# A change to a kernel

A Trainium2 kernel in Tile for eight cores. Each change is traced through the code before it is run; then its result is given, and at the end why.

## The inputs

From the reference program:

~~~python
D_MODEL = 2048
BATCH = 1
SEQ = 256
DEPTH = 1
HEAD_DIM = 128
A_HEADS = 4
A_WIDTH = A_HEADS * HEAD_DIM
A_BLOCK = 256
A_TOPK = 3
A_QCHUNK = 32
RPE_BUCKETS = 32
RPE_MAX_DIST = 128
B_HEADS = 4
B_DK = 128
B_DV = 256
B_KWIDTH = B_HEADS * B_DK
B_VWIDTH = B_HEADS * B_DV
B_LOWRANK = 16
B_GATE_NORM = 16.0
B_CHUNK = 64
C_GROUPS = 4
C_GROUP_DIM = 128
C_WIDTH = C_GROUPS * C_GROUP_DIM
C_CHUNK = 128
N_BRANCH = 3
D_FF = 4 * D_MODEL
EPS = 1e-6
NEG_INF = -1e30
IN_WIDTHS = (A_WIDTH, A_WIDTH, A_WIDTH, B_KWIDTH, B_KWIDTH, B_VWIDTH, B_VWIDTH, B_LOWRANK, C_WIDTH, C_WIDTH, D_MODEL, D_MODEL, D_MODEL)
IN_WIDTH = sum(IN_WIDTHS)
kernel_name = "hybrid_moba_gla_gmlp_block"
_first_inputs = setup_float32
_narrow_inputs = setup_float32
~~~

The reference program's inputs, by name, type and shape, before any split over the cores:

~~~text
x: bfloat16 [1, 256, 2048]
rpe_table: bfloat16 [32, 4]
norm1_g: bfloat16 [1, 2048]
w_in: bfloat16 [1, 2048, 11792]
q_norm_g: bfloat16 [1, 128]
k_norm_g: bfloat16 [1, 128]
gla_lr_w: bfloat16 [1, 16, 512]
gla_lr_b: bfloat16 [1, 512]
gla_out_g: bfloat16 [1, 256]
sg_ln_g: bfloat16 [1, 512]
sg_ln_b: bfloat16 [1, 512]
sg_w: bfloat16 [1, 4, 128, 128]
sg_b: bfloat16 [1, 4, 128]
w_br_a: bfloat16 [1, 512, 2048]
w_br_b: bfloat16 [1, 1024, 2048]
w_br_c: bfloat16 [1, 512, 2048]
w_o: bfloat16 [1, 2048, 2048]
norm2_g: bfloat16 [1, 2048]
w_ff1: bfloat16 [1, 2048, 8192]
w_ff2: bfloat16 [1, 8192, 2048]
~~~

## The kernel

This version passes the check below. Parts that the changes do not touch are left out, as marked.

~~~python
import contextlib
import math
import numpy as np
import concourse.bass as bass
from concourse import mybir
BF = mybir.dt.bfloat16
F32 = mybir.dt.float32
ACT = mybir.ActivationFunctionType
OP = mybir.AluOpType
AX = mybir.AxisListType
EPS = 1e-6
NEG = -1e30
GROUP = [list(range(8))]
C8 = ("core_a", "core_b", "hbm")
def input_shard_spec():
    return {
        "w_br_a": (None, None, C8),
        "w_br_b": (None, None, C8),
        "w_br_c": (None, None, C8),
        "w_o": (None, None, C8),
        "norm2_g": (None, C8),
        "w_ff1": (None, None, C8),
        "w_ff2": (None, None, C8),
    }
# ... lines 25 to 32 left out
    basis = np.zeros((33, 512), np.float32)
    valid = dist >= 0
    basis[bucket[valid], j[valid]] = 1.0
    basis[32, ~valid] = NEG
    return basis
def kernel(tc, ins, outs):
    nc = tc.nc
    out = outs[0][0]
    pid = nc.partition_id()
    w_in = ins["w_in"][0].rearrange("(k p) c -> p k c", p=128)
    c_basis = nc.inline_tensor(_bias_basis(), name="c_basis")
    scr = nc.dram_tensor("bias_scr", [2, 128, 512], BF)
    DEP = mybir.DependencyInfo(mybir.DependencyClass.Sync, mybir.DependencyReason.DATA)
    chain = []
    holds = []
    def load(dst, src):
        d = nc.sync.dma_start(out=dst, in_=src)
        for w in holds:
            tc.add_manual_dep(d.ins, w, DEP, reason="load behind exchange")
        holds.clear()
        if len(chain) >= 4:
            tc.add_manual_dep(d.ins, chain[-4], DEP, reason="bounded loads in flight")
        chain.append(d.ins.name)
    with contextlib.ExitStack() as st:
        st.enter_context(tc.manual_schedule(engines={mybir.EngineType.SP, mybir.EngineType.PE, mybir.EngineType.Activation, mybir.EngineType.DVE}))
        K = st.enter_context(tc.sbuf_pool(name="keep", bufs=1))
        PG = st.enter_context(tc.psum_pool(name="pg", bufs=2))
        PT = st.enter_context(tc.psum_pool(name="pt", bufs=2))
        PM = st.enter_context(tc.psum_pool(name="pm", bufs=4))
        def mmt(w=512):
            return PM.tile([128, 512], F32, name="mm")
        def gt_():
            return PG.tile([128, 512], F32, name="gg")
        def trt():
            return PT.tile([128, 8, 128], BF, name="tr")
        wbr = K.tile([128, 16, 256], BF, name="wbr")
        wo = K.tile([128, 16, 256], BF, name="wo")
        w1 = K.tile([128, 16, 1024], BF, name="w1")
        w2 = K.tile([128, 64, 256], BF, name="w2")
        gth = K.tile([128, 6, 256], BF, name="gth")
        ypay = K.tile([128, 512], BF, name="ypay")
        yall = K.tile([128, 8, 512], BF, name="yall")
        mpay = K.tile([128, 512], BF, name="mpay")
        mall = [K.tile([128, 8, 256], BF, name=f"mall{j}") for j in range(2)]
        hpay = K.tile([128, 512], BF, name="hpay")
        hall = [K.tile([128, 8, 256], BF, name=f"hall{j}") for j in range(2)]
        xo = K.tile([128, 2, 256], BF, name="xo")
        xoT = K.tile([128, 2, 256], F32, name="xoT")
        g2 = K.tile([128, 2], F32, name="g2")
        g2h = K.tile([128, 2], F32, name="g2h")
        hrow = K.tile([128, 2, 256], F32, name="hrow")
        ssq = K.tile([128, 2], F32, name="ssq")
# ... lines 85 to 87 left out
        def load_w1(q):
            for b in range(4):
                load(w1[:, 4 * b:4 * b + 4, q * 256:(q + 1) * 256], w1v[:, 4 * b:4 * b + 4, q * 256:(q + 1) * 256])
        def load_w2(q):
            for b in range(4):
                rr = slice(4 * (b // 2), 4 * (b // 2) + 4)
                load(w2s[:, rr, q, b % 2], w2v[:, rr, q, b % 2])
        ident = K.tile([128, 128], BF, name="ident")
        g2b = K.tile([128, 2], BF, name="g2b")
        identf = K.tile([128, 128], F32, name="identf")
        warm = K.tile([128, 512], BF, name="warm")
        nc.vector.memset(warm[:], 0.0)
        wps = PG.tile([128, 512], F32, name="gg")
        for _ in range(3):
            nc.tensor.matmul(wps[:], lhsT=warm[:, 0:128], rhs=warm[:], start=True, stop=True)
        mhalf = K.tile([128, 2], F32, name="mhalf")
        nc.vector.memset(mhalf[:], -0.5)
        def rsq(ap):
            nc.gpsimd.tensor_tensor(out=ap, in0=ap, in1=mhalf[:, 0:ap.shape[1]], op=OP.pow)
        ones = K.tile([128, 128], F32, name="ones")
        nc.gpsimd.memset(ones[:], 1.0)
        nc.gpsimd.affine_select(out=identf[:], in_=ones[:], pattern=[[-1, 128]], compare_op=OP.is_equal, fill=0.0, base=0, channel_multiplier=1)
        nc.vector.tensor_copy(ident[:], identf[:])
        with tc.collective(replica_groups=GROUP, shared_outs=[yall[:]] + [m[:] for m in mall] + [m[:] for m in hall], sems=5) as cc:
            def post(E, gate_half):
                inc = cc.remote_dma_broadcast_einops(yall[:], ypay[:], remote_sem=cc.sems[0], repeat="R p f -> S p R f")
                cc.wait_inc(cc.sems[0], inc, acquire=[yall[:]])
                chain.clear()
                for b in range(4):
                    load(wo[:, 4 * b:4 * b + 4], ins["w_o"][0].rearrange("(k p) c -> p k c", p=128)[:, 4 * b:4 * b + 4])
                def ya(i, t):
                    return yall[:, 1 + 4 * (i // 2), (i % 2) * 256 + t * 128:(i % 2) * 256 + t * 128 + 128]
                def yb_(i, t):
                    return yall[:, 2 * (i // 2), (i % 2) * 256 + t * 128:(i % 2) * 256 + t * 128 + 128]
                def yc(g, t):
                    return yall[:, 3 + 4 * t, g * 128:(g + 1) * 128]
                with tc.sbuf_pool(name="mid", bufs=1) as M:
                    def merge(t):
                        acc = None
                        for gi, src, base, n in ((0, ya, 0, 4), (2, yc, 12, 4), (1, yb_, 4, 8)):
                            ps = mmt()
                            for j in range(2):
                                for k in range(n):
                                    nc.tensor.matmul(ps[:, j * 128:(j + 1) * 128], lhsT=wbr[:, base + k, j * 128:(j + 1) * 128], rhs=src(k, t), start=(k == 0), stop=(k == n - 1))
                            m = M.tile([128, 256], F32, name=f"m{gi}", bufs=2)
                            nc.vector.scalar_tensor_tensor(out=m[:], in0=gth[:, gi * 2 + t, :], scalar=1.0, in1=ps[:, 0:256], op0=OP.add, op1=OP.mult)
                            if acc is not None:
                                dst = mpay[:, t * 256:(t + 1) * 256] if gi == 1 else m[:]
                                last = nc.vector.tensor_tensor(out=dst, in0=acc[:], in1=m[:], op=OP.add)
                            acc = m
                        inc = cc.remote_dma_broadcast_einops(mall[t][:], mpay[:, t * 256:(t + 1) * 256], remote_sem=cc.sems[1 + t], repeat="R p f -> S p R f")
                        cc.wait_inc(cc.sems[1 + t], inc, acquire=[mall[t][:]])
                        return last
                    def project(t):
                        ps = mmt()
                        for j in range(2):
                            for k in range(16):
                                nc.tensor.matmul(ps[:, j * 128:(j + 1) * 128], lhsT=wo[:, k, j * 128:(j + 1) * 128], rhs=mall[t][:, k // 2, (k % 2) * 128:(k % 2) * 128 + 128], start=(k == 0), stop=(k == 15))
                        for j in range(2):
                            last = nc.vector.scalar_tensor_tensor(out=hpay[:, t * 256 + j * 128:t * 256 + (j + 1) * 128], in0=ps[:, j * 128:(j + 1) * 128], scalar=g2h[:, j:j + 1], in1=xoT[:, j, t * 128:(t + 1) * 128], op0=OP.mult, op1=OP.add)
                        inc = cc.remote_dma_broadcast_einops(hall[t][:], hpay[:, t * 256:(t + 1) * 256], remote_sem=cc.sems[3 + t], repeat="R p f -> S p R f")
                        cc.wait_inc(cc.sems[3 + t], inc, acquire=[hall[t][:]])
                        return last
                    def rows(t):
                        ps = mmt()
                        for k in range(16):
                            nc.tensor.matmul(ps[:, 0:256], lhsT=mall[t][:, k // 2, (k % 2) * 128:(k % 2) * 128 + 128], rhs=wo[:, k, :], start=(k == 0), stop=(k == 15))
                        nc.vector.scalar_tensor_tensor(out=hrow[:, t, :], in0=ps[:, 0:256], scalar=0.5, in1=xo[:, t, :], op0=OP.mult, op1=OP.add)
                        hj = M.tile([128, 256], F32, name="hj")
                        nc.scalar.activation(out=hj[:], in_=hrow[:, t, :], func=ACT.Square, accum_out=ssq[:, t:t + 1])
                    gate_half(1, 0)
                    merge(0)
                    gate_half(1, 1)
                    nc.vector.tensor_copy(g2[:], g2b[:])
                    nc.vector.tensor_scalar(out=g2h[:], in0=g2[:], scalar1=0.5, scalar2=None, op0=OP.mult)
                    pt = trt()
                    for i in range(2):
                        for j in range(2):
                            nc.tensor.transpose(pt[:, j * 2 + i, :], xo[:, i, j * 128:(j + 1) * 128], ident[:])
                    for j in range(2):
                        nc.vector.tensor_scalar(out=xoT[:, j, :], in0=pt[:, j * 2:j * 2 + 2, :].rearrange("p a b -> p (a b)"), scalar1=g2[:, j:j + 1], scalar2=None, op0=OP.mult)
                    m1 = merge(1)
                    load_w1(0)
# ... lines 171 to 179 left out
            with tc.sbuf_pool(name="early", bufs=1) as E:
                xT = E.tile([128, 16, 256], BF, name="xT")
                wbuf = E.tile([128, 16, 1024], BF, name="wbuf")
                wg = E.tile([128, 3, 16, 256], BF, name="wg")
                rstd = E.tile([128, 2], F32, name="rstd")
                rbc = E.tile([128, 256], F32, name="rbc")
                ss4 = E.tile([128, 2, 2], F32, name="ss4")
                rb = E.tile([128, 2, 128], F32, name="rb")
                g1r = E.tile([16, 128], BF, name="g1r")
                g1T = E.tile([128, 16], F32, name="g1T")
# ... lines 190 to 195 left out
                def front():
                    nc.scalar.preload_act_table_set("exp_and_others")
                    gp = trt()
                    nc.tensor.transpose(gp[:, 0, 0:16], g1r[:], ident[0:16, 0:16])
                    nc.vector.tensor_copy(g1T[:], gp[:, 0, 0:16])
                    def sq(h, i):
                        nc.scalar.activation(out=w2[:, 60:64, :].rearrange("p a b -> p (a b)"), in_=x[:, i, h * 1024:(h + 1) * 1024], func=ACT.Square, accum_out=ss4[:, i, h:h + 1])
                    for c in range(8):
                        if c % 2 == 0:
                            ps = trt()[:, 0:4, :]
                        else:
                            ps = PG.tile([128, 8, 128], BF, name="gg")[:, 0:4, :]
                        for kk in range(2):
                            for i in range(2):
                                nc.tensor.transpose(ps[:, kk * 2 + i, :], x[:, i, (2 * c + kk) * 128:(2 * c + kk + 1) * 128], ident[:])
                        nc.vector.tensor_tensor(out=xT[:, 2 * c:2 * c + 2, :], in0=ps.rearrange("p (k i) t -> p k (i t)", i=2), in1=g1T[:, 2 * c:2 * c + 2].rearrange("p (k o) -> p k o", o=1).to_broadcast([128, 2, 256]), op=OP.mult)
                        if c == 3:
                            sq(0, 0)
                            sq(0, 1)
                    sq(1, 0)
                    sq(1, 1)
                    nc.vector.tensor_tensor(out=rstd[:], in0=ss4[:, :, 0], in1=ss4[:, :, 1], op=OP.add)
                    nc.vector.tensor_scalar(out=rstd[:], in0=rstd[:], scalar1=1.0 / 2048, scalar2=EPS, op0=OP.mult, op1=OP.add)
                    rsq(rstd[:])
                    nc.vector.tensor_copy(rb[:], rstd[:].rearrange("p (i o) -> p i o", o=1).to_broadcast([128, 2, 128]))
                front()
                wps = gt_()
                for _ in range(3):
                    nc.tensor.matmul(wps[:], lhsT=warm[:, 0:128], rhs=warm[:], start=True, stop=True)
                def make_rbc():
                    psr = mmt()
                    for i in range(2):
                        nc.tensor.matmul(psr[:, i * 128:(i + 1) * 128], lhsT=rb[:, i, :], rhs=identf[:], start=True, stop=True)
                    nc.vector.tensor_copy(rbc[:], psr[:, 0:256])
                def load_gates():
                    for gi in (0, 2, 1):
                        off = 5648 + 2048 * gi
                        for b in range(4):
                            load(wg[:, gi, 4 * b:4 * b + 4], w_in[:, 4 * b:4 * b + 4, bass.ds(pid * 256 + off, 256)])
                    load_wbr()
                    nc.sync.dma_start(out=xo[:], in_=xv[:, :, bass.ds(pid * 256, 256)])
                    nc.sync.dma_start(out=g2b[:], in_=ins["norm2_g"][0, :].rearrange("(j p) -> p j", p=128))
                def gate_full(gi, j):
                    ps = gt_()
                    for k in range(16):
                        nc.tensor.matmul(ps[:, 0:256], lhsT=wg[:, gi, k, j * 128:(j + 1) * 128], rhs=xT[:, k, :], start=(k == 0), stop=(k == 15))
                        if k < 15:
                            yield
                    gl = E.tile([128, 256], F32, name="gl", bufs=2)
                    nc.vector.tensor_tensor(out=gl[:], in0=ps[:, 0:256], in1=rbc[:], op=OP.mult)
                    nc.scalar.activation(out=gth[:, gi * 2:gi * 2 + 2, j * 128:(j + 1) * 128], in_=gl[:].rearrange("p (t c) -> p t c", t=2), func=ACT.Tanh, scale=0.5)
                    yield
                def gate_half(gi, t):
                    ps = gt_()
                    ts = slice(t * 128, (t + 1) * 128)
                    for j in range(2):
                        for k in range(16):
                            nc.tensor.matmul(ps[:, j * 128:(j + 1) * 128], lhsT=wg[:, gi, k, j * 128:(j + 1) * 128], rhs=xT[:, k, ts], start=(k == 0), stop=(k == 15))
                    gl = E.tile([128, 256], F32, name="gl", bufs=2)
                    nc.vector.tensor_tensor(out=gl[:].rearrange("p (j t) -> p j t", j=2), in0=ps[:, 0:256].rearrange("p (j t) -> p j t", j=2), in1=rbc[:, ts].rearrange("p (o t) -> p o t", o=1).to_broadcast([128, 2, 128]), op=OP.mult)
                    nc.scalar.activation(out=gth[:, gi * 2 + t, :], in_=gl[:], func=ACT.Tanh, scale=0.5)
                def gate_seq():
                    for gi in (0, 2):
                        for j in range(2):
                            yield from gate_full(gi, j)
                fill = []
                def pump(n=10 ** 6):
                    for _ in range(n):
                        if next(fill[0], 1) == 1:
                            break
                def start_gates():
                    fill[:] = [gate_seq()]
                def load_wbr():
                    for n, base, cnt in (("w_br_a", 0, 4), ("w_br_c", 12, 4), ("w_br_b", 4, 8)):
                        for b in range(cnt // 4):
                            load(wbr[:, base + 4 * b:base + 4 * b + 4], ins[n][0].rearrange("(k p) c -> p k c", p=128)[:, 4 * b:4 * b + 4])
                def arm_b(A):
                    chain.clear()
# ... lines 274 to 276 left out
                    lrw = A.tile([16, 128], BF, name="lrw")
                    lrb16 = A.tile([128, 1], BF, name="lrb16")
                    ong = A.tile([128, 256], BF, name="ong")
# ... lines 280 to 290 left out
                    gm = A.tile([128, 2, 64], F32, name="gm")
                    nc.gpsimd.affine_select(out=gm[:].rearrange("p a b -> p (a b)"), in_=ones[:], pattern=[[1, 128]], compare_op=OP.is_ge, fill=0.0, base=0, channel_multiplier=-1)
                    nc.gpsimd.affine_select(out=gm[:, 1, :], in_=gm[:, 1, :], pattern=[[0, 64]], compare_op=OP.is_ge, fill=0.0, base=-64, channel_multiplier=1)
                    gmi = A.tile([128, 128], mybir.dt.uint32, name="gmi")
                    nc.gpsimd.tensor_copy(gmi[:], gm[:].rearrange("p a b -> p (a b)"))
                    rmask = A.tile([128, 4, 64], F32, name="rmask")
                    nc.gpsimd.memset(rmask[:], 1.0)
                    nc.gpsimd.memset(rmask[:, :, 0:1], 0.0)
                    qz = A.tile([128, 3, 128], BF, name="qz")
                    nc.gpsimd.memset(qz[:], 0.0)
                    a_sb = A.tile([128, 2, 128], BF, name="a_sb")
                    nc.gpsimd.memset(a_sb[:], 0.0)
                    lrb = A.tile([128, 1], F32, name="lrb")
                    hr = A.tile([128, 2], F32, name="hr")
# ... lines 305 to 308 left out
                    lrs = A.tile([128, 2, 16], BF, name="lrs")
                    v = A.tile([128, 2, 256], BF, name="v")
                    for i in range(2):
                        nc.vector.tensor_scalar(out=lrs[:, i, :], in0=pvl[i][:, 256:272], scalar1=rstd[:, i:i + 1], scalar2=None, op0=OP.mult)
                    make_rbc()
                    pk = mmt()
                    def k_mm(k0, k1):
                        for k in range(k0, k1):
                            nc.tensor.matmul(pk[:, 0:256], lhsT=wk[:, k, :], rhs=xT[:, k, :], start=(k == 0), stop=(k == 15))
                    k_mm(0, 4)
                    plt = trt()
                    for i in range(2):
                        nc.tensor.transpose(plt[0:16, i, :], lrs[:, i, :], ident[:])
                    lrT = A.tile([16, 2, 128], BF, name="lrT")
                    nc.vector.tensor_copy(lrT[:], plt[0:16, 0:2, :])
                    nc.vector.tensor_copy(lrb[:], lrb16[:])
                    for i in range(2):
                        nc.scalar.activation(out=v[:, i, :], in_=pvl[i][:, 0:256], func=ACT.Copy, scale=rstd[:, i:i + 1])
                    k_mm(4, 8)
                    pz = mmt()
                    nc.tensor.matmul(pz[:, 0:256], lhsT=lrw[:], rhs=lrT[:].rearrange("p a b -> p (a b)"), start=True, stop=True)
                    k_mm(8, 16)
                    az = A.tile([128, 256], F32, name="az")
                    mz = A.tile([128, 256], F32, name="mz")
                    nc.scalar.activation(out=az[:], in_=pz[:, 0:256], func=ACT.Abs, bias=lrb[:])
                    nc.vector.tensor_scalar(out=mz[:], in0=pz[:, 0:256], scalar1=lrb[:], scalar2=0.0, op0=OP.add, op1=OP.min)
                    nc.scalar.activation(out=az[:], in_=az[:], func=ACT.Exp, scale=-1.0)
                    nc.scalar.activation(out=az[:], in_=az[:], func=ACT.Ln, bias=1.0)
                    nc.vector.tensor_tensor(out=mz[:], in0=mz[:], in1=az[:], op=OP.subtract)
                    bc = A.tile([128, 256], F32, name="bc")
                    nc.vector.tensor_tensor_scan(out=bc[:], data0=rmask[:].rearrange("p a b -> p (a b)"), data1=mz[:], initial=0.0, op0=OP.mult, op1=OP.add)
                    ep = A.tile([128, 256], F32, name="ep")
                    en = A.tile([128, 256], F32, name="en")
                    ed = A.tile([128, 256], F32, name="ed")
                    epr = A.tile([128, 256], F32, name="epr")
# ... lines 344 to 349 left out
                    kinv = A.tile([128, 256], BF, name="kinv")
                    kend = A.tile([128, 256], BF, name="kend")
                    qd = A.tile([128, 256], BF, name="qd")
# ... lines 353 to 365 left out
                    rs = A.tile([128, 2, 256], F32, name="rs")
                    rl = A.tile([128, 2, 256], F32, name="rl")
                    nc.vector.tensor_scalar(out=hr[:], in0=rstd[:], scalar1=0.5, scalar2=None, op0=OP.mult)
                    def r_mm(i, k0, k1):
                        for k in range(k0, k1):
                            nc.tensor.matmul(pr[i][:, 0:256], lhsT=xT[:, k, i * 128:(i + 1) * 128], rhs=wr[:, k, :], start=(k == 0), stop=(k == 15))
                    def r_ev(i):
                        nc.scalar.activation(out=rs[:, i, :], in_=pr[i][:, 0:256], func=ACT.Tanh, scale=hr[:, i:i + 1])
                        nc.vector.scalar_tensor_tensor(out=rl[:, i, :], in0=pr[i][:, 0:256], scalar=hr[:, i:i + 1], in1=ong[:], op0=OP.mult, op1=OP.mult)
                        nc.vector.scalar_tensor_tensor(out=rs[:, i, :], in0=rs[:, i, :], scalar=1.0, in1=rl[:, i, :], op0=OP.add, op1=OP.mult)
# ... lines 376 to 378 left out
                    kes = A.tile([128, 2, 128], BF, name="kes")
# ... lines 380 to 387 left out
                    S = [A.tile([128, 256], BF, name=f"S{c}") for c in range(3)]
# ... lines 389 to 399 left out
                    oss = A.tile([128, 2], F32, name="oss")
                    yb = A.tile([128, 2, 256], BF, name="yb")
# ... lines 402 to 415 left out
                    def y_ev(i):
                        r_ev(i)
                        nc.vector.scalar_tensor_tensor(out=yb[:, i, :], in0=po[i][:, 0:256], scalar=oss[:, i:i + 1], in1=rs[:, i, :], op0=OP.mult, op1=OP.mult)
# ... lines 419 to 421 left out
                    start_gates()
                    pt = trt()
                    for j in range(2):
                        nc.tensor.transpose(pt[:, j * 2, :], yb[:, 0, j * 128:(j + 1) * 128], ident[:])
                    pump(12)
                    for j in range(2):
                        nc.tensor.transpose(pt[:, j * 2 + 1, :], yb[:, 1, j * 128:(j + 1) * 128], ident[:])
                    nc.vector.tensor_copy(ypay[:], pt[:, 0:4, :].rearrange("p a b -> p (a b)"))
                    pump()
                def arm_a(A):
                    chain.clear()
                    a = pid // 4
                    wq, wk, wv = wbuf[:, :, 0:256], wbuf[:, :, 256:512], wbuf[:, :, 512:768]
                    tab = A.tile([33, 2], BF, name="tab")
                    nc.vector.memset(tab[:], 1.0)
                    basis = A.tile([33, 512], BF, name="basis")
                    qg16 = A.tile([128, 2], BF, name="qg16")
                    for w, off in ((wq, 0), (wk, 512), (wv, 1024)):
                        for b in range(4):
                            load(w[:, 4 * b:4 * b + 4, :], w_in[:, 4 * b:4 * b + 4, bass.ds(a * 256 + off, 256)])
                        if off == 0:
                            nc.sync.dma_start(out=tab[0:32, :], in_=ins["rpe_table"][:, bass.ds(a * 2, 2)])
                            nc.gpsimd.dma_start(out=basis[:], in_=c_basis[:, :])
                            nc.sync.dma_start(out=qg16[:, 0:1], in_=ins["q_norm_g"][0, :].rearrange("(p o) -> p o", o=1))
                            nc.sync.dma_start(out=qg16[:, 1:2], in_=ins["k_norm_g"][0, :].rearrange("(p o) -> p o", o=1))
                    load_gates()
                    def rows(w):
                        ps = [mmt() for _ in range(2)]
                        for k in range(16):
                            for i in range(2):
                                nc.tensor.matmul(ps[i][:, 0:256], lhsT=xT[:, k, i * 128:(i + 1) * 128], rhs=w[:, k, :], start=(k == 0), stop=(k == 15))
                        return ps
                    pq = rows(wq)
                    tabb = A.tile([33, 2, 128], BF, name="tabb")
                    nc.vector.tensor_copy(tabb[:], tab[:].rearrange("p (h o) -> p h o", o=1).to_broadcast([33, 2, 128]))
                    rrs = A.tile([128, 2, 512], BF, name="rrs")
                    for hh in range(2):
                        pb = gt_()
                        nc.tensor.matmul(pb[:], lhsT=tabb[:, hh, :], rhs=basis[:], start=True, stop=True)
                        nc.vector.tensor_copy(rrs[:, hh, :], pb[:])
                    nc.gpsimd.dma_start(out=scr[:, :, :].rearrange("h p j -> p h j"), in_=rrs[:])
                    bias = A.tile([128, 2, 2, 256], BF, name="bias")
                    for i in range(2):
                        n = 128 * (i + 1)
                        nc.gpsimd.dma_start(out=bias[:, i, :, 0:n], in_=bass.AP(tensor=scr, offset=255 - 128 * i, ap=[[511, 128], [128 * 512, 2], [1, n]]))
                    qkg = A.tile([128, 1], F32, name="qkg")
                    qgf = A.tile([128, 2], F32, name="qgf")
                    nc.vector.tensor_copy(qgf[:], qg16[:])
                    nc.vector.tensor_scalar(out=qkg[:], in0=qgf[:, 0:1], scalar1=qgf[:, 1:2], scalar2=128 ** -0.5, op0=OP.mult, op1=OP.mult)
                    r2 = A.tile([128, 2, 2], F32, name="r2")
                    r1 = A.tile([128, 2, 2], F32, name="r1")
                    r3 = rstd[:].rearrange("p (i o) -> p i o", o=1).to_broadcast([128, 2, 2])
                    nc.vector.tensor_copy(r1[:], r3)
                    nc.vector.scalar_tensor_tensor(out=r2[:], in0=r1[:], scalar=1.0 / 128, in1=r1[:], op0=OP.mult, op1=OP.mult)
                    qkT = A.tile([128, 2, 2, 256], BF, name="qkT")
                    qs = A.tile([128, 2, 2, 2], F32, name="qs")
                    mh4 = A.tile([128, 4], F32, name="mh4")
                    nc.gpsimd.memset(mh4[:], -0.5)
                    def norm(qi, pq):
                        s3 = qs[:, qi]
                        s4 = s3.rearrange("p i h -> p (i h)")
                        for i in range(2):
                            for hh in range(2):
                                qj = A.tile([128, 128], F32, name="qj", bufs=2)
# ... lines 486 to 490 left out
                        qn = A.tile([128, 2, 2, 128], BF, name="qn", bufs=2)
# ... lines 492 to 494 left out
                    def flip(qi, qn):
                        pt = trt()
                        for hh in range(2):
                            for i in range(2):
                                nc.tensor.transpose(pt[:, hh * 2 + i, :], qn[:, i, hh, :], ident[:])
                        src = pt[:, 0:4, :].rearrange("p (h i) t -> p h (i t)", h=2)
                        if qi == 0:
                            nc.vector.tensor_scalar(out=qkT[:, 0], in0=src, scalar1=qkg[:], scalar2=None, op0=OP.mult)
                        else:
                            nc.scalar.copy(qkT[:, 1], src)
                    qn = norm(0, pq)
                    pk = rows(wk)
                    flip(0, qn)
                    kn = norm(1, pk)
                    v = A.tile([128, 2, 256], BF, name="va")
                    pv = rows(wv)
                    flip(1, kn)
                    for i in range(2):
                        nc.scalar.activation(out=v[:, i, :], in_=pv[i][:, 0:256], func=ACT.Copy, scale=rstd[:, i:i + 1])
                    start_gates()
                    pT = A.tile([128, 2, 3, 128], BF, name="pT")
                    units = [(hh, i) for hh in range(2) for i in range(2)]
                    ps_ = {}
                    for hh, i in units:
                        n = 128 * (i + 1)
                        pc = mmt()
                        nc.tensor.matmul(pc[:, 0:n], lhsT=qkT[:, 0, hh, i * 128:(i + 1) * 128], rhs=qkT[:, 1, hh, 0:n], start=True, stop=True)
                        sc = A.tile([128, 256], F32, name="sc", bufs=2)
                        mx = A.tile([128, 2], F32, name="mx", bufs=4)
                        nc.vector.tensor_tensor(out=sc[:, 0:n], in0=pc[:, 0:n], in1=bias[:, i, hh, 0:n], op=OP.add)
                        nc.vector.tensor_reduce(out=mx[:, 0:1], in_=sc[:, 0:n], axis=AX.X, op=OP.max, negate=True)
                        p = A.tile([128, 256], BF, name="p", bufs=4)
                        nc.scalar.activation(out=p[:, 0:n], in_=sc[:, 0:n], func=ACT.Exp, bias=mx[:, 0:1], accum_out=mx[:, 1:2])
                        ps_[hh, i] = (p, mx, n)
                    make_rbc()
                    def soft(hh, i):
                        p, mx, n = ps_[hh, i]
                        nc.vector.reciprocal(out=mx[:, 1:2], in_=mx[:, 1:2])
                        nc.vector.tensor_scalar(out=p[:, 0:n], in0=p[:, 0:n], scalar1=mx[:, 1:2], scalar2=None, op0=OP.mult)
                    def flip_p(hh, i):
                        p, mx, n = ps_[hh, i]
                        pt = trt()
                        for b in range(i + 1):
                            nc.tensor.transpose(pt[:, b, :], p[:, b * 128:(b + 1) * 128], ident[:])
                        nc.vector.tensor_copy(pT[:, hh, i:2 * i + 1, :], pt[:, 0:i + 1, :])
                    def outp(hh):
                        py = mmt()
                        vs = slice(hh * 128, hh * 128 + 128)
                        nc.tensor.matmul(py[:, 0:128], lhsT=v[:, 0, vs], rhs=pT[:, hh, 0, :], start=True, stop=True)
                        nc.tensor.matmul(py[:, 128:256], lhsT=v[:, 0, vs], rhs=pT[:, hh, 1, :], start=True, stop=False)
                        nc.tensor.matmul(py[:, 128:256], lhsT=v[:, 1, vs], rhs=pT[:, hh, 2, :], start=False, stop=True)
                        nc.scalar.copy(ypay[:, hh * 256:(hh + 1) * 256], py[:, 0:256])
                    for hh in range(2):
                        for i in range(2):
                            soft(hh, i)
                            pump(10 if hh == 0 else 6)
                            flip_p(hh, i)
                        if hh == 1:
                            outp(0)
                    pump(4)
                    outp(1)
                    pump()
                def arm_c(A):
                    chain.clear()
                    half = pid // 4
                    wv, wu = wbuf[:, :, 0:512], wbuf[:, :, 512:1024]
                    lng = A.tile([128, 512], BF, name="lng")
                    lnb = A.tile([128, 512], BF, name="lnb")
                    sgb = A.tile([128, 512], BF, name="sgb")
                    sgw = A.tile([128, 4, 128], BF, name="sgw")
# ... lines 565 to 574 left out
                    xc = A.tile([128, 16, 128], BF, name="xc")
                    for b in range(4):
                        nc.vector.tensor_copy(xc[:, 4 * b:4 * b + 4], xT[:, 4 * b:4 * b + 4, bass.ds(half * 128, 128)])
                    rc = A.tile([128, 1], F32, name="rc")
                    nc.vector.tensor_copy(rc[:], rstd[:, bass.ds(half, 1)])
                    cm = A.tile([128, 128], F32, name="cm")
                    nc.gpsimd.affine_select(out=cm[:], in_=ones[:], pattern=[[1, 128]], compare_op=OP.is_ge, fill=0.0, base=0, channel_multiplier=-1)
                    cmi = A.tile([128, 128], mybir.dt.uint16, name="cmi")
                    nc.gpsimd.tensor_copy(cmi[:], cm[:])
                    wT = A.tile([128, 4, 128], BF, name="wT")
# ... lines 585 to 589 left out
                    rbcc = A.tile([128, 128], F32, name="rbcc")
# ... lines 591 to 596 left out
                    gv = A.tile([128, 512], F32, name="gv")
                    mu = A.tile([128, 4], F32, name="mu")
                    nc.scalar.activation(out=gv[:], in_=pv[:], func=ACT.Gelu_apprx_tanh, scale=rc[:], accum_out=mu[:, 0:1])
                    nc.vector.tensor_scalar(out=mu[:, 1:2], in0=mu[:, 0:1], scalar1=-1.0 / 512, scalar2=None, op0=OP.mult)
                    gj = A.tile([128, 512], F32, name="gj")
# ... lines 602 to 606 left out
                    vl = A.tile([128, 512], BF, name="vl")
# ... lines 608 to 613 left out
                    for g in range(4):
                        nc.tensor.matmul(pm[:, g * 128:(g + 1) * 128], lhsT=vl[:, g * 128:(g + 1) * 128], rhs=wT[:, g, :], start=True, stop=True)
                    ul = A.tile([128, 4, 128], F32, name="ul")
                    nc.vector.tensor_tensor(out=ul[:], in0=pu[:].rearrange("p (g t) -> p g t", g=4), in1=rbcc[:].rearrange("p (o t) -> p o t", o=1).to_broadcast([128, 4, 128]), op=OP.mult)
                    nc.scalar.activation(out=ul[:], in_=ul[:], func=ACT.Gelu_apprx_tanh)
                    mx = A.tile([128, 512], F32, name="mxc")
                    nc.vector.tensor_tensor(out=mx[:], in0=pm[:], in1=sgb[:], op=OP.add)
                    nc.vector.tensor_tensor(out=ypay[:], in0=mx[:], in1=ul[:].rearrange("p g t -> p (g t)"), op=OP.mult)
                    start_gates()
                    pump()
                with tc.If(pid % 4 == 3) as isc:
                    with tc.sbuf_pool(name="armc", bufs=1, reuse_waits="tile") as A:
                        arm_c(A)
                with isc.Else():
                    with tc.If(pid % 2 == 0) as isb:
                        with tc.sbuf_pool(name="armb", bufs=1, reuse_waits="tile") as A:
                            arm_b(A)
                    with isb.Else():
                        with tc.sbuf_pool(name="arma", bufs=1, reuse_waits="tile") as A:
                            arm_a(A)
                post(E, gate_half)
        with tc.sbuf_pool(name="late", bufs=1) as L:
            NP = 4
            apay = [L.tile([128, 516 if q == 0 else 512], BF, name=f"ap{q}") for q in range(NP)]
            aall = [L.tile([128, 8, 516 if q == 0 else 512], BF, name=f"aa{q}") for q in range(NP)]
            fpay = L.tile([128, 2, 256], BF, name="fpay")
            fall = [L.tile([128, 8, 256], BF, name=f"fall{i}") for i in range(2)]
            tot = L.tile([128, 2], F32, name="tot")
            with tc.collective(replica_groups=GROUP, shared_outs=[a[:] for a in aall] + [f[:] for f in fall], sems=NP + 2) as cc:
                nc.vector.tensor_copy(apay[0][:, 512:514], ssq[:])
                nc.vector.tensor_tensor(out=apay[0][:, 514:516], in0=ssq[:], in1=apay[0][:, 512:514], op=OP.subtract)
                def ffn1(q):
                    hh, t = q // 2, q % 2
                    for b in range(2):
# ... lines 648 to 652 left out
                        rl = L.tile([128, 256], F32, name="rl", bufs=2)
                        nc.scalar.activation(out=rl[:], in_=ps[:, 0:256], func=ACT.Relu)
                        last = nc.vector.tensor_tensor(out=apay[q][:, b * 256:(b + 1) * 256], in0=rl[:], in1=rl[:], op=OP.mult)
                    inc = cc.remote_dma_broadcast_einops(aall[q][:], apay[q][:], remote_sem=cc.sems[q], repeat="R p f -> S p R f")
                    cc.wait_inc(cc.sems[q], inc, acquire=[aall[q][:]])
                    return last
                for q in range(NP):
# ... lines 660 to 663 left out
                tot4 = L.tile([128, 4], F32, name="tot4")
# ... lines 665 to 670 left out
                for q in range(NP):
# ... lines 672 to 678 left out
                    inc = cc.remote_dma_broadcast_einops(fall[t][:], fpay[:, t, :], remote_sem=cc.sems[NP + t], repeat="R p f -> S p R f")
                    cc.wait_inc(cc.sems[NP + t], inc, acquire=[fall[t][:]])
                    nc.sync.dma_start(out=ov[t], in_=fall[t][:])
~~~

## The check

Each version is built for the chip and then run in the instruction-level simulator with its race detector on. The run must end, and the outputs must be finite and agree with the reference within bounds. A version can fail by a data race, a semaphore race, a deadlock, NaN or inf, wrong values, a read of memory that it has not written, or a refusal by the build. The simulator fills memory that was never written with NaN and refuses most reads of bytes that still belong to an earlier tile. Tile gives a tile its slot at its first write; tiles of one tag take their slots in the order in which the code first writes them, while other ready work may be reordered; a deadlock over slots is found when the kernel is built. The race detector takes semaphore waits and drains, with what follows from them, as order. Queue order serves between TensorE's matmuls and transposes, except in the row-tile case below; on another engine it does not order a compute instruction's write after an earlier compute instruction's read, whatever the distance. It also counts as data races, when nothing orders them, two engines on one PSUM bank and 32-partition quadrant, reads included; two matmuls from different row tiles of one tiling mode into one bank and quadrant; and two Pool instructions in which different Q7 cores both read or both write the same 16 partitions, the cores being counted from each operand's start partition. A wait on an engine's compute instruction covers its earlier compute instructions. Most reads of SBUF or PSUM bytes last written under another tensor's name are refused, padding included.

## Change 1, to the kernel above

~~~diff
--- before.py
+++ after.py
@@ -98,7 +98,7 @@
         warm = K.tile([128, 512], BF, name="warm")
         nc.vector.memset(warm[:], 0.0)
         wps = PG.tile([128, 512], F32, name="gg")
-        for _ in range(3):
+        for _ in range(5):
             nc.tensor.matmul(wps[:], lhsT=warm[:, 0:128], rhs=warm[:], start=True, stop=True)
         mhalf = K.tile([128, 2], F32, name="mhalf")
         nc.vector.memset(mhalf[:], -0.5)
@@ -109,9 +109,7 @@
         nc.gpsimd.affine_select(out=identf[:], in_=ones[:], pattern=[[-1, 128]], compare_op=OP.is_equal, fill=0.0, base=0, channel_multiplier=1)
         nc.vector.tensor_copy(ident[:], identf[:])
         with tc.collective(replica_groups=GROUP, shared_outs=[yall[:]] + [m[:] for m in mall] + [m[:] for m in hall], sems=5) as cc:
-            def post(E, gate_half):
-                inc = cc.remote_dma_broadcast_einops(yall[:], ypay[:], remote_sem=cc.sems[0], repeat="R p f -> S p R f")
-                cc.wait_inc(cc.sems[0], inc, acquire=[yall[:]])
+            def post(E, gate_full, gate_half):
                 chain.clear()
                 for b in range(4):
                     load(wo[:, 4 * b:4 * b + 4], ins["w_o"][0].rearrange("(k p) c -> p k c", p=128)[:, 4 * b:4 * b + 4])
@@ -155,6 +153,8 @@
                         nc.vector.scalar_tensor_tensor(out=hrow[:, t, :], in0=ps[:, 0:256], scalar=0.5, in1=xo[:, t, :], op0=OP.mult, op1=OP.add)
                         hj = M.tile([128, 256], F32, name="hj")
                         nc.scalar.activation(out=hj[:], in_=hrow[:, t, :], func=ACT.Square, accum_out=ssq[:, t:t + 1])
+                    for _ in gate_full(2, 1):
+                        pass
                     gate_half(1, 0)
                     merge(0)
                     gate_half(1, 1)
@@ -218,10 +218,15 @@
                     nc.vector.tensor_scalar(out=rstd[:], in0=rstd[:], scalar1=1.0 / 2048, scalar2=EPS, op0=OP.mult, op1=OP.add)
                     rsq(rstd[:])
                     nc.vector.tensor_copy(rb[:], rstd[:].rearrange("p (i o) -> p i o", o=1).to_broadcast([128, 2, 128]))
+                tab4 = E.tile([33, 4], BF, name="tab4")
+                basis = E.tile([33, 512], BF, name="basis")
+                nc.vector.memset(tab4[:], 1.0)
+                nc.scalar.dma_start(out=tab4[0:32, :], in_=ins["rpe_table"][:, :])
+                nc.gpsimd.dma_start(out=basis[:], in_=c_basis[:, :])
                 front()
                 wps = gt_()
                 for _ in range(3):
-                    nc.tensor.matmul(wps[:], lhsT=warm[:, 0:128], rhs=warm[:], start=True, stop=True)
+                    nc.tensor.matmul(wps[:, 0:256], lhsT=warm[:, 0:128], rhs=warm[:, 0:256], start=True, stop=True)
                 def make_rbc():
                     psr = mmt()
                     for i in range(2):
@@ -255,9 +260,11 @@
                     nc.vector.tensor_tensor(out=gl[:].rearrange("p (j t) -> p j t", j=2), in0=ps[:, 0:256].rearrange("p (j t) -> p j t", j=2), in1=rbc[:, ts].rearrange("p (o t) -> p o t", o=1).to_broadcast([128, 2, 128]), op=OP.mult)
                     nc.scalar.activation(out=gth[:, gi * 2 + t, :], in_=gl[:], func=ACT.Tanh, scale=0.5)
                 def gate_seq():
-                    for gi in (0, 2):
-                        for j in range(2):
-                            yield from gate_full(gi, j)
+                    for gi, j in ((0, 0), (0, 1), (2, 0)):
+                        yield from gate_full(gi, j)
+                def send_y():
+                    inc = cc.remote_dma_broadcast_einops(yall[:], ypay[:], remote_sem=cc.sems[0], repeat="R p f -> S p R f")
+                    cc.wait_inc(cc.sems[0], inc, acquire=[yall[:]])
                 fill = []
                 def pump(n=10 ** 6):
                     for _ in range(n):
@@ -310,12 +317,10 @@
                     v = A.tile([128, 2, 256], BF, name="v")
                     for i in range(2):
                         nc.vector.tensor_scalar(out=lrs[:, i, :], in0=pvl[i][:, 256:272], scalar1=rstd[:, i:i + 1], scalar2=None, op0=OP.mult)
-                    make_rbc()
                     pk = mmt()
                     def k_mm(k0, k1):
                         for k in range(k0, k1):
                             nc.tensor.matmul(pk[:, 0:256], lhsT=wk[:, k, :], rhs=xT[:, k, :], start=(k == 0), stop=(k == 15))
-                    k_mm(0, 4)
                     plt = trt()
                     for i in range(2):
                         nc.tensor.transpose(plt[0:16, i, :], lrs[:, i, :], ident[:])
@@ -324,10 +329,10 @@
                     nc.vector.tensor_copy(lrb[:], lrb16[:])
                     for i in range(2):
                         nc.scalar.activation(out=v[:, i, :], in_=pvl[i][:, 0:256], func=ACT.Copy, scale=rstd[:, i:i + 1])
-                    k_mm(4, 8)
+                    make_rbc()
                     pz = mmt()
                     nc.tensor.matmul(pz[:, 0:256], lhsT=lrw[:], rhs=lrT[:].rearrange("p a b -> p (a b)"), start=True, stop=True)
-                    k_mm(8, 16)
+                    k_mm(0, 16)
                     az = A.tile([128, 256], F32, name="az")
                     mz = A.tile([128, 256], F32, name="mz")
                     nc.scalar.activation(out=az[:], in_=pz[:, 0:256], func=ACT.Abs, bias=lrb[:])
@@ -427,21 +432,17 @@
                     for j in range(2):
                         nc.tensor.transpose(pt[:, j * 2 + 1, :], yb[:, 1, j * 128:(j + 1) * 128], ident[:])
                     nc.vector.tensor_copy(ypay[:], pt[:, 0:4, :].rearrange("p a b -> p (a b)"))
+                    send_y()
                     pump()
                 def arm_a(A):
                     chain.clear()
                     a = pid // 4
                     wq, wk, wv = wbuf[:, :, 0:256], wbuf[:, :, 256:512], wbuf[:, :, 512:768]
-                    tab = A.tile([33, 2], BF, name="tab")
-                    nc.vector.memset(tab[:], 1.0)
-                    basis = A.tile([33, 512], BF, name="basis")
                     qg16 = A.tile([128, 2], BF, name="qg16")
                     for w, off in ((wq, 0), (wk, 512), (wv, 1024)):
                         for b in range(4):
                             load(w[:, 4 * b:4 * b + 4, :], w_in[:, 4 * b:4 * b + 4, bass.ds(a * 256 + off, 256)])
                         if off == 0:
-                            nc.sync.dma_start(out=tab[0:32, :], in_=ins["rpe_table"][:, bass.ds(a * 2, 2)])
-                            nc.gpsimd.dma_start(out=basis[:], in_=c_basis[:, :])
                             nc.sync.dma_start(out=qg16[:, 0:1], in_=ins["q_norm_g"][0, :].rearrange("(p o) -> p o", o=1))
                             nc.sync.dma_start(out=qg16[:, 1:2], in_=ins["k_norm_g"][0, :].rearrange("(p o) -> p o", o=1))
                     load_gates()
@@ -451,19 +452,19 @@
                             for i in range(2):
                                 nc.tensor.matmul(ps[i][:, 0:256], lhsT=xT[:, k, i * 128:(i + 1) * 128], rhs=w[:, k, :], start=(k == 0), stop=(k == 15))
                         return ps
-                    pq = rows(wq)
                     tabb = A.tile([33, 2, 128], BF, name="tabb")
-                    nc.vector.tensor_copy(tabb[:], tab[:].rearrange("p (h o) -> p h o", o=1).to_broadcast([33, 2, 128]))
+                    nc.vector.tensor_copy(tabb[:], tab4[:, bass.ds(a * 2, 2)].rearrange("p (h o) -> p h o", o=1).to_broadcast([33, 2, 128]))
                     rrs = A.tile([128, 2, 512], BF, name="rrs")
                     for hh in range(2):
                         pb = gt_()
                         nc.tensor.matmul(pb[:], lhsT=tabb[:, hh, :], rhs=basis[:], start=True, stop=True)
-                        nc.vector.tensor_copy(rrs[:, hh, :], pb[:])
-                    nc.gpsimd.dma_start(out=scr[:, :, :].rearrange("h p j -> p h j"), in_=rrs[:])
+                        nc.scalar.copy(rrs[:, hh, :], pb[:])
+                    nc.scalar.dma_start(out=scr[:, :, :].rearrange("h p j -> p h j"), in_=rrs[:])
                     bias = A.tile([128, 2, 2, 256], BF, name="bias")
                     for i in range(2):
                         n = 128 * (i + 1)
-                        nc.gpsimd.dma_start(out=bias[:, i, :, 0:n], in_=bass.AP(tensor=scr, offset=255 - 128 * i, ap=[[511, 128], [128 * 512, 2], [1, n]]))
+                        nc.scalar.dma_start(out=bias[:, i, :, 0:n], in_=bass.AP(tensor=scr, offset=255 - 128 * i, ap=[[511, 128], [128 * 512, 2], [1, n]]))
+                    pq = rows(wq)
                     qkg = A.tile([128, 1], F32, name="qkg")
                     qgf = A.tile([128, 2], F32, name="qgf")
                     nc.vector.tensor_copy(qgf[:], qg16[:])
@@ -511,48 +512,62 @@
                     flip(1, kn)
                     for i in range(2):
                         nc.scalar.activation(out=v[:, i, :], in_=pv[i][:, 0:256], func=ACT.Copy, scale=rstd[:, i:i + 1])
+                    make_rbc()
                     start_gates()
+                    pump(4)
                     pT = A.tile([128, 2, 3, 128], BF, name="pT")
                     units = [(hh, i) for hh in range(2) for i in range(2)]
                     ps_ = {}
-                    for hh, i in units:
+                    def score(u):
+                        hh, i = units[u]
                         n = 128 * (i + 1)
                         pc = mmt()
                         nc.tensor.matmul(pc[:, 0:n], lhsT=qkT[:, 0, hh, i * 128:(i + 1) * 128], rhs=qkT[:, 1, hh, 0:n], start=True, stop=True)
-                        sc = A.tile([128, 256], F32, name="sc", bufs=2)
-                        mx = A.tile([128, 2], F32, name="mx", bufs=4)
+                        ps_[u] = (pc, n, i, hh, A.tile([128, 256], F32, name="sc", bufs=2), A.tile([128, 2], F32, name="mx", bufs=4), A.tile([128, 256], BF, name="p", bufs=4))
+                    def expo(u):
+                        pc, n, i, hh, sc, mx, p = ps_[u]
                         nc.vector.tensor_tensor(out=sc[:, 0:n], in0=pc[:, 0:n], in1=bias[:, i, hh, 0:n], op=OP.add)
                         nc.vector.tensor_reduce(out=mx[:, 0:1], in_=sc[:, 0:n], axis=AX.X, op=OP.max, negate=True)
-                        p = A.tile([128, 256], BF, name="p", bufs=4)
                         nc.scalar.activation(out=p[:, 0:n], in_=sc[:, 0:n], func=ACT.Exp, bias=mx[:, 0:1], accum_out=mx[:, 1:2])
-                        ps_[hh, i] = (p, mx, n)
-                    make_rbc()
-                    def soft(hh, i):
-                        p, mx, n = ps_[hh, i]
+                    def soft(u):
+                        pc, n, i, hh, sc, mx, p = ps_[u]
                         nc.vector.reciprocal(out=mx[:, 1:2], in_=mx[:, 1:2])
                         nc.vector.tensor_scalar(out=p[:, 0:n], in0=p[:, 0:n], scalar1=mx[:, 1:2], scalar2=None, op0=OP.mult)
-                    def flip_p(hh, i):
-                        p, mx, n = ps_[hh, i]
+                    def flip_p(u):
+                        pc, n, i, hh, sc, mx, p = ps_[u]
                         pt = trt()
                         for b in range(i + 1):
                             nc.tensor.transpose(pt[:, b, :], p[:, b * 128:(b + 1) * 128], ident[:])
-                        nc.vector.tensor_copy(pT[:, hh, i:2 * i + 1, :], pt[:, 0:i + 1, :])
+                        nc.scalar.copy(pT[:, hh, i:2 * i + 1, :], pt[:, 0:i + 1, :])
                     def outp(hh):
                         py = mmt()
                         vs = slice(hh * 128, hh * 128 + 128)
                         nc.tensor.matmul(py[:, 0:128], lhsT=v[:, 0, vs], rhs=pT[:, hh, 0, :], start=True, stop=True)
                         nc.tensor.matmul(py[:, 128:256], lhsT=v[:, 0, vs], rhs=pT[:, hh, 1, :], start=True, stop=False)
                         nc.tensor.matmul(py[:, 128:256], lhsT=v[:, 1, vs], rhs=pT[:, hh, 2, :], start=False, stop=True)
-                        nc.scalar.copy(ypay[:, hh * 256:(hh + 1) * 256], py[:, 0:256])
-                    for hh in range(2):
-                        for i in range(2):
-                            soft(hh, i)
-                            pump(10 if hh == 0 else 6)
-                            flip_p(hh, i)
-                        if hh == 1:
-                            outp(0)
+                        nc.vector.tensor_copy(ypay[:, hh * 256:(hh + 1) * 256], py[:, 0:256])
+                    for u in range(4):
+                        score(u)
+                    expo(0)
+                    expo(1)
+                    soft(0)
+                    pump(10)
+                    flip_p(0)
+                    expo(2)
+                    soft(1)
+                    pump(5)
+                    flip_p(1)
+                    expo(3)
+                    soft(2)
+                    pump(5)
+                    flip_p(2)
+                    outp(0)
+                    soft(3)
                     pump(4)
+                    flip_p(3)
+                    pump(2)
                     outp(1)
+                    send_y()
                     pump()
                 def arm_c(A):
                     chain.clear()
@@ -619,19 +634,20 @@
                     mx = A.tile([128, 512], F32, name="mxc")
                     nc.vector.tensor_tensor(out=mx[:], in0=pm[:], in1=sgb[:], op=OP.add)
                     nc.vector.tensor_tensor(out=ypay[:], in0=mx[:], in1=ul[:].rearrange("p g t -> p (g t)"), op=OP.mult)
+                    send_y()
                     start_gates()
                     pump()
-                with tc.If(pid % 4 == 3) as isc:
-                    with tc.sbuf_pool(name="armc", bufs=1, reuse_waits="tile") as A:
-                        arm_c(A)
-                with isc.Else():
+                with tc.If(pid % 4 == 1) as isa:
+                    with tc.sbuf_pool(name="arma", bufs=1, reuse_waits="tile") as A:
+                        arm_a(A)
+                with isa.Else():
                     with tc.If(pid % 2 == 0) as isb:
                         with tc.sbuf_pool(name="armb", bufs=1, reuse_waits="tile") as A:
                             arm_b(A)
                     with isb.Else():
-                        with tc.sbuf_pool(name="arma", bufs=1, reuse_waits="tile") as A:
-                            arm_a(A)
-                post(E, gate_half)
+                        with tc.sbuf_pool(name="armc", bufs=1, reuse_waits="tile") as A:
+                            arm_c(A)
+                post(E, gate_full, gate_half)
         with tc.sbuf_pool(name="late", bufs=1) as L:
             NP = 4
             apay = [L.tile([128, 516 if q == 0 else 512], BF, name=f"ap{q}") for q in range(NP)]
~~~

### Trace

1. The diff in order.
 - Warm-up matmuls go from 3 to 5, into `wps` (tag gg).
 - `post` loses its `yall` broadcast and wait, and runs `gate_full(2, 1)` first.
 - New E tiles `tab4` [33,4] and `basis` [33,512]; second warm-up narrowed to 256 columns.
 - `gate_seq` drops (2,1); new `send_y` (`cc.sems[0]`, `ypay`, `yall`).
 - arm_b: `make_rbc` moves after `v`; `k_mm` becomes one call; `send_y` before `pump()`.
 - arm_a: bias build moves ahead of `rows(wq)`, onto ScalarE copies and DMAs; scores are split into `score`/`expo`; evacuations swap engines; `send_y` added.
 - arm_c: `send_y` before the gates. The `If` order changes.

2. Which core runs what? Before: `pid % 4 == 3` gave c (3, 7), even gave b (0, 2, 4, 6), the rest a (1, 5). Now `pid % 4 == 1` gives a (1, 5), even gives b, the rest is 3, 7, so c. The `yall` indices in `ya` (1, 5), `yb_` (0, 2, 4, 6) and `yc` (3, 7) still match.

3. Does each core send and wait once? Every arm calls `send_y` once, and exactly one arm runs per core, so `cc.sems[0]` gets one broadcast from each of eight cores, as before. Could a core wait before sending? Inside `send_y` the broadcast precedes the wait, and nothing a core needs for its own send depends on `yall`, so no cross-core cycle forms. The broadcast reads `ypay` after its last writer: in arm_b the copy from `pt`, in arm_a both `outp` calls, in arm_c the final `tensor_tensor`. Readers of `yall` are in `merge`, after the `If`; the acquire names `yall[:]`. How the builder counts one semaphore traced in three branches is not printed; this remains a risk.

4. Gates: does `gth` get filled? `gate_seq` yields (0,0), (0,1), (2,0); `post` exhausts (2,1), writing `gth[:, 4:6, 128:256]`; `gate_half(1, t)` fills index 2 and 3. `merge(0)` reads `gth` 0, 4, 2, all traced earlier. `rbc` is made in arms a and b before any gate. For arm_c its maker sits in left-out lines untouched by the diff; the old order also ran its gates there. `wg`, `xT`, `rbc` and `gl` are E tiles and E is still open in `post`.

5. New operands. `tab4` is memset on all 33 rows, then a ScalarE DMA overwrites rows 0 to 31 with the table's four head columns; row 32 stays 1.0. Tile orders that overlap. `basis` is fp32 in DRAM and bf16 in SBUF, hence a cast; the Trainium skill (DMA) ties a cast to GpSimd, and it is still on `nc.gpsimd`. `rrs`, `scr` and `bias` are all bf16, so moving those copies to the ScalarE queue is legal. `tab4[:, bass.ds(a * 2, 2)]` takes columns 0:2 for pid 1 and 2:4 for pid 5; VectorE already uses `bass.ds` on `xT` and `rstd`. ScalarE reads PSUM `pb` and `pt` and writes SBUF, which is allowed.

6. Is the DRAM round trip ordered? Two `bias` reads follow the `scr` write. Queue order would not suffice; a completion wait is needed. `scr` is the same named DRAM tensor on both sides, and Tile's access history supplies the wait whichever queue issues it. The highest read, i=0, is 255 + 127*511 + 127 = 65279, below 65536, plus one head block of 65536: inside the 131072 elements.

7. arm_b banks. mm holds four slots. First writes here run `pvl[0]`, `pvl[1]`, `psr`, `pz`, then `pk`, because `pk` is only named early. `pk` needs a freed slot: `pvl` is freed by the `lrs` reads and the `v` activations, traced earlier; `psr` by the `rbc` copy. None of those depends on `pk`, so no cycle appears. `k_mm(0, 16)` still starts at k=0 and stops at k=15.

8. arm_a banks. mm first writes: pq 2, pk 2, pv 2, psr, then pc0 to pc3, then py0 and py1. The four pc tiles need pv and psr released: the `v` copies and `rbc` copy come earlier in order. py0 and py1 need two pc tiles released; `expo(0)` and `expo(1)` have read theirs long before. Is `sc` with two bufs a lock, as four are named in `score`? The slot is taken at the first write, in `expo`. sc2 needs exp 0 finished, traced before. `mx` and `p` have four each.

9. Pump trips: pump(4) runs k=0..3; pump(10) reaches k=13; the first pump(5) passes k=15, issuing the `gl` multiply and Tanh. These depend only on finished gate matmuls and `rbc`. The four engines listed in `manual_schedule` (SP, PE, Activation, DVE) follow one common program order, so waits for data among them point backward. `flip_p` writes pT slots 0, or 1 to 2; `outp(0)` follows flips 0 and 1, and `outp(1)` follows 2 and 3. `soft(3)` follows `expo(3)`.

10. Space, with 32-byte padding, printed tiles only. Keep: 81920 of weights, 30720 from `gth` to `hall`, 7424 of middling tiles, 160 of small ones: 120224. E before: 70016. arm_b: 21696. Total 211936; the Trainium skill (SBUF) gives about 208 KiB usable, 212992. Growth: `basis` 1024 and `tab4` 32, so 1056, total 212992. It fits with nothing to spare if the left-out lines allocate nothing; arms a and c are smaller than b. The total rests on "about", so a refusal stays possible though not shown.

11. Warm-ups: neither `wps` tile is ever read, and the matmuls of each are TensorE writes to one tile in queue order. The narrowed matmuls read `warm[:, 0:256]`, which was memset.

12. Weighing: no printed line produces a race, a wrong value or a cycle. The riskiest new access is the read of `yall` in `merge` after a wait made inside a branch; `cc.wait_inc(cc.sems[0], inc, acquire=[yall[:]])`, run once per core, closes it. The tight SBUF total is the most likely way to fail. The forecast is a pass with that doubt.

Verdict before the run: it passes the check (chance of passing: 64 in 100).

### Result

The version was refused by the build.

~~~text
ValueError: Not enough space for pool "armb" with 21.1875 kb per partition, max_allocated=0 in MemoryType.SB. There was 21.03125 kb per partition left
Pool allocated at kernel.py:712
~~~

## Trying a fix

The build refuses pool "armb": it needs 21.1875 kb, which is 21696 bytes and matches step 10, but 21.03125 kb, or 21536 bytes, is left. The shortfall is 160 bytes. Before the change, 1056 bytes more were free. `basis = E.tile([33, 512], BF, name="basis")` takes 1024 of them on every partition, and `tab4` takes 32, both still held while the arm pool opens. Step 10 expected an exact fit; unlisted allocations or a slightly smaller limit likely account for the 160. The `basis` line sets off the refusal, since `tab4` alone would fit. A repair can keep the early load without new bytes for `basis`. `hpay` has exactly 512 bf16 columns and, in the printed lines, is first written in `project`, long after the bias matmuls, so its first 33 partitions can carry the basis.

~~~diff
--- before.py
+++ after.py
@@ -220,8 +220,7 @@
                     nc.vector.tensor_copy(rb[:], rstd[:].rearrange("p (i o) -> p i o", o=1).to_broadcast([128, 2, 128]))
                 tab4 = E.tile([33, 4], BF, name="tab4")
-                basis = E.tile([33, 512], BF, name="basis")
                 nc.vector.memset(tab4[:], 1.0)
                 nc.scalar.dma_start(out=tab4[0:32, :], in_=ins["rpe_table"][:, :])
-                nc.gpsimd.dma_start(out=basis[:], in_=c_basis[:, :])
+                nc.gpsimd.dma_start(out=hpay[0:33, :], in_=c_basis[:, :])
                 front()
                 wps = gt_()
@@ -458,5 +457,5 @@
                     for hh in range(2):
                         pb = gt_()
-                        nc.tensor.matmul(pb[:], lhsT=tabb[:, hh, :], rhs=basis[:], start=True, stop=True)
+                        nc.tensor.matmul(pb[:], lhsT=tabb[:, hh, :], rhs=hpay[0:33, :], start=True, stop=True)
                         nc.scalar.copy(rrs[:, hh, :], pb[:])
                     nc.scalar.dma_start(out=scr[:, :, :].rearrange("h p j -> p h j"), in_=rrs[:])
~~~

The patch returns 1024 bytes, so 22560 are left for the 21696 of "armb", a margin of 864. `project` rewrites all 128 partitions and 512 columns of `hpay` before the broadcasts, and Tile orders those writes after the basis load and matmuls. The new risk is a left-out early use of `hpay`. The refusal may also have hidden a fault in the moved sends or the reordered arms, which weighs more than the space. Chance of passing: 77 in 100.

The patched version passed the check.

The run confirms that freeing `basis` cures the shortage, and the check finds no second fault behind it; what holds the other 160 bytes stays open, and the patched version was not run on a chip. The early load and the rest of the change are kept. The price is that the writes of `hpay` in `project` now come after the basis load and matmuls. `mpay` has the same shape and, in the printed lines, is first written in `merge`, so it looks usable in the same way; that was not run.

## Why change 1 failed

The rule is plain capacity, and the message reports it: pools that are open together must fit together. A tile with 33 rows reserves its bytes on every partition.

Before the change `tab` and `basis` were tiles of arm_a's own pool. arm_b runs in a sibling branch with a pool of its own, so it did not pay for them.

On a chip. The build refuses this version, so no program exists and nothing reaches a chip.

The trace in hindsight. Step 10 went wrong in its conclusion. Its sums over the printed tiles are right, the total for arm_b and the growth included. It then compared a sum of 212992 with a limit of 212992 and wrote "It fits with nothing to spare if the left-out lines allocate nothing".

That limit was taken as exact, although the Trainium skill (SBUF) gives only about 208 KiB as usable and the same step noted this. By the message, 212832 bytes were available to the tiles counted there. It does not say whether the allocator's limit is lower or something uncounted holds the difference.

A sum landing on an approximate limit to the byte, reached through tiles moved from one arm's pool into the pool shared by all arms, was the sign in the printed code. Step 12 named the space total as the likeliest failure but still ranked a pass above it.

Steps 3 and 12 treat `cc.wait_inc` as a wait executed in the branch. It only declares a count, and this core's later accesses to `yall` wait for it. This did not affect the result: the patched version keeps `send_y` in all three arms and passes.

To carry over. When a change moves tiles from one branch's pool into an enclosing pool, add up every sibling branch again with the new bytes. Treat a total that lands on the approximate 208 KiB as one that the build may refuse, not as a fit.
